# A change to a kernel

A Trainium2 kernel in raw Bass. Each change is traced through the code before it is run; then its result is given, and at the end why.

## The inputs

From the reference program:

~~~python
D_MODEL = 1024
BATCH = 1
SEQ = 1024
DEPTH = 1
DEC_BATCH = 8
DEC_SEQ = 16
PAST_LEN = 512
CHUNK = 64
RET_HEADS = 4
RET_DK = D_MODEL // RET_HEADS
RET_DV = D_MODEL // RET_HEADS
HG_DK = 128
HG_HEADS = D_MODEL // HG_DK
HG_DV = D_MODEL // HG_HEADS
HG_BLOCK = 16
D_FF = 4 * D_MODEL
ROPE_BASE = 10000.0
EPS = 1e-6
RET_QK = RET_HEADS * RET_DK
RET_V = RET_HEADS * RET_DV
HG_QK = HG_HEADS * HG_DK
HG_V = HG_HEADS * HG_DV
IN_SIZES = (RET_QK, RET_QK, RET_V, RET_V, HG_QK, HG_QK, HG_V, HG_V, D_MODEL, D_MODEL)
D_IN = RET_QK * 2 + RET_V * 2 + HG_QK * 2 + HG_V * 2 + D_MODEL * 2
kernel_name = 'retnet_hgrn2_gated_parallel_stream'
_drawn_inputs = setup_inputs
def setup_inputs(seed: int = 0) -> dict:
    key = jax.random.key(seed)
    ks = jax.random.split(key, 16)
    f32 = jnp.float32
    nrm = lambda k, shape, s: jax.random.normal(k, shape, f32) * s
    return {
        'x_prompt': nrm(ks[0], (BATCH, SEQ, D_MODEL), 1.0),
        'x_sample': nrm(ks[1], (DEC_BATCH, DEC_SEQ, D_MODEL), 1.0),
        'state_ret': nrm(ks[2], (DEPTH, DEC_BATCH, RET_HEADS, RET_DK, RET_DV), 0.5),
        'state_hgrn': nrm(ks[3], (DEPTH, DEC_BATCH, HG_HEADS, HG_DK, HG_DV), 0.5),
        'lb_logits': nrm(ks[4], (DEPTH + 1, HG_QK), 0.5),
        'w_in': nrm(ks[5], (DEPTH, D_MODEL, D_IN), D_MODEL ** -0.5),
        'w_a': nrm(ks[6], (DEPTH, RET_V, D_MODEL), RET_V ** -0.5),
        'w_b': nrm(ks[7], (DEPTH, HG_V, D_MODEL), HG_V ** -0.5),
        'w_out': nrm(ks[8], (DEPTH, D_MODEL, D_MODEL), D_MODEL ** -0.5),
        'w_up': nrm(ks[9], (DEPTH, D_MODEL, D_FF), D_MODEL ** -0.5),
        'w_down': nrm(ks[10], (DEPTH, D_FF, D_MODEL), D_FF ** -0.5),
        'g_pre_mix': 1.0 + nrm(ks[11], (DEPTH, D_MODEL), 0.05),
        'g_post_mix': 1.0 + nrm(ks[12], (DEPTH, D_MODEL), 0.05),
        'g_pre_ffn': 1.0 + nrm(ks[13], (DEPTH, D_MODEL), 0.05),
        'g_post_ffn': 1.0 + nrm(ks[14], (DEPTH, D_MODEL), 0.05),
    }
def setup_inputs(seed=0):
    import zlib
    import numpy as np
    out = dict(_drawn_inputs(seed))
    spreads = {}
    factors = {}
    for name, (base, spread) in spreads.items():
        noise = np.random.default_rng([zlib.crc32(name.encode()), seed]).standard_normal(out[name].shape)
        drawn = base * np.exp(spread * noise) if base else spread * noise
        out[name] = __import__('jax').numpy.asarray(drawn.astype(out[name].dtype))
    for name, factor in factors.items():
        out[name] = (out[name] * factor).astype(out[name].dtype)
    return out
~~~

## The kernel

This version passes the check below. Parts that the changes do not touch are left out, as marked.

~~~python
import concourse.bass as bass
from concourse import mybir
from contextlib import ExitStack
F32 = mybir.dt.float32
F32R = mybir.dt.float32r
U32 = mybir.dt.uint32
ALU = mybir.AluOpType
ACT = mybir.ActivationFunctionType
P = 128
D = 1024
KT = D // P
TP = 1024
NS, TS = 8, 16
T = TP + NS * TS
NT = T // P
NTP = TP // P
CH = T // 3
NC = 3
TPC = NT // NC
RH, RD = 4, 256
HH, HD = 8, 128
FF = 4 * D
DIN = 10 * D
LEV = 7
LEVS = 4
PAST = 512
EPS = 1e-6
RET_SLOTS = 8 * NC
HG_BLOCKS = 5
HG_SLOTS = HG_BLOCKS * NC
RA = 8
HA = 3
R_NORM = (12, 15, 18)
H_NORM = (8, 11, 13)
class Chain:
    def __init__(self, eng, sem):
        self.eng, self.sem, self.n = eng, sem, 0
    def __call__(self, ins):
        self.n += 1
        ins.then_inc(self.sem, 1)
        self.eng.wait_ge(self.sem, self.n)
    def reset(self):
        self.eng.sem_clear(self.sem)
        self.n = 0
def program(nc, a, o, scr):
    ctx = ExitStack()
    with ctx:
        def sem(name):
            return ctx.enter_context(nc.semaphore(name))
        def sb(name, shape, dt=F32, stack=ctx):
            return stack.enter_context(nc.sbuf_tensor(name, shape, dt))
# ... lines 52 to 54 left out
        OF = [sb(f"OF{i}", [P, D], F32, pf) for i in range(2)]
        pf.close()
        XH, XL = sb("XH", [P, KT, T], F32R), sb("XL", [P, KT, T], F32R)
        WRAW = [sb(f"WRAW{i}", [P, 1024]) for i in range(2)]
        WHI = [sb(f"WHI{i}", [P, KT, P], F32R) for i in range(2)]
        WLO = [sb(f"WLO{i}", [P, KT, P], F32R) for i in range(2)]
# ... lines 61 to 63 left out
        LB = sb("LB", [P, 2, HH])
        LBM = sb("LBM", [P, HH])
        LBC = sb("LBC", [P, 2, HH])
# ... lines 67 to 71 left out
        psum = [ctx.enter_context(nc.psum_tensor(f"bank{i}", [P, 512], F32)) for i in range(8)]
        PT, PSC, PRB, PO, PST = psum[3], psum[4], psum[5], psum[6], psum[7]
        p0 = ExitStack()
        XR = [sb(f"XR{i}", [P, D], F32, p0) for i in range(NT)]
        HR = [sb(f"HR{i}", [P, D], F32, p0) for i in range(2)]
        TM = [sb(f"TM{i}", [P, 4, P], F32, p0) for i in range(2)]
        SQJ = sb("SQJ", [P, D], F32, p0)
        p0.close()
        pa = ExitStack()
        ZST = [sb(f"ZST{i}", [P, T], F32, pa) for i in range(2)]
        KVT = [sb(f"KVT{i}", [P, 2, 256], F32, pa) for i in range(2)]
        ATT = [sb(f"ATT{i}", [P, P], F32, pa) for i in range(2)]
        SQ = sb("SQ", [P, 2, CH], F32, pa)
        SG = sb("SG", [P, 2, CH], F32, pa)
        MS = sb("MS", [P, TPC], F32, pa)
        RST = sb("RST", [P, TPC], F32, pa)
        DG = sb("DG", [P, TPC, P], F32, pa)
        UB = sb("UB", [P, 2, CH], F32, pa)
        ones = sb("ones", [P, P], F32, pa)
        MK = sb("MK", [P, LEV, 64], U32, pa)
        RM = sb("RM", [P, NS], F32, pa)
        pr = ExitStack()
        ZQ = sb("ZQ", [P, 2, T], F32, pr)
        ZK = sb("ZK", [P, 2, T], F32, pr)
        ZV = sb("ZV", [P, 2, T], F32, pr)
        ZG = [sb(f"ZG{i}", [P, 2, CH], F32, pr) for i in range(2)]
        QR = sb("QR", [P, 2, T], F32, pr)
        KR = sb("KR", [P, 2, T], F32, pr)
        QX = ZQ
        RTMP = sb("RTMP", [P, 2, CH], F32, pr)
        PTMP = sb("PTMP", [P, 2, CH], F32, pr)
        CS = sb("CS", [P, 2, T], F32, pr)
        HC = sb("HC", [P, 4 * P + 12], F32, pr)
        XI = HC[:, 0:2 * P].rearrange("p (a n) -> p a n", a=2)
        DM = HC[:, 2 * P:4 * P].rearrange("p (a n) -> p a n", a=2)
        ZETA, G128, G16 = (HC[:, 4 * P + i:4 * P + i + 1] for i in range(3))
        SR = sb("SR", [P, 2, RD], F32, pr)
        S8B = sb("S8B", [P, 4, 2, RD], F32, pr)
        S8A = ZK[:, :, :].rearrange("p a t -> p (a t)")[:, 0:4 * 2 * RD].rearrange("p (b d e) -> p b d e", b=4, d=2)
# ... lines 111 to 113 left out
        HZ = [sb(f"HZ{i}", [P, T], F32, ph) for i in range(4)]
        FG = HZ[1]
        KK, PP, RR = (sb(n, [P, T], F32, ph) for n in ("KK", "PP", "RR"))
        QP, KRH = (sb(n, [P, T], F32, ph) for n in ("QP", "KRH"))
        OH = QP
        QE = [sb(f"QE{i}", [P, LEV, CH // 2], F32, ph) for i in range(2)]
        KE = [sb(f"KE{i}", [P, LEV, CH], F32, ph) for i in range(2)]
        FT = sb("FT", [P, CH], F32, ph)
        SH = sb("SH", [P, HD], F32, ph)
        SH8 = sb("SH8", [P, NS, HD], F32, ph)
        KM8 = [(SQ, SG, UB)[b // 3][:, 1, (b % 3) * HD:(b % 3 + 1) * HD] for b in range(NS)]
        URAW = sb("URAW", [P, CH], F32, ph)
        UA = [[HZ[k // NC][:, k % NC * CH:(k % NC + 1) * CH] for k in range(KT - 1)] + [URAW[:, :]]] + \
# ... lines 127 to 130 left out
        MIX = sb("MIX", [P, KT, T], F32, pb)
# ... lines 132 to 135 left out
        MG = [sb(f"MG{i}", [P, T], F32, pb) for i in range(2)]
# ... lines 137 to 139 left out
        WOH, WOL = sb("WOH", [P, KT, D], F32R, pd), sb("WOL", [P, KT, D], F32R, pd)
# ... lines 141 to 147 left out
        GB = sb("GB", [P, D], F32, pd2)
        pd2.close()
        pe_ = ExitStack()
        UH, UL = sb("UH", [P, 4, T], F32R, pe_), sb("UL", [P, 4, T], F32R, pe_)
        ACC = sb("ACC", [P, NT, D], F32, pe_)
        WDH, WDL = sb("WDH", [P, 4, D], F32R, pe_), sb("WDL", [P, 4, D], F32R, pe_)
# ... lines 154 to 158 left out
        mm = sem("mm")
# ... lines 160 to 185 left out
        R, H = Heads("r"), Heads("h")
# ... lines 187 to 202 left out
        NRB = 10 * KT
        NB1 = NRB + 2 * KT
        W_OUT = NB1
        W_FFN = W_OUT + KT
        def half(n):
            return n // 2, n % 2
        def z_block(n):
            if n < 32:
                h, j = divmod(n, 8)
                return (j // 2) * D + h * RD + (j % 2) * P, n
            if n < 40:
                h, j = divmod(n - 32, 4)
                return (4 + j) * D + h * HD, n
            i, j = divmod(n - 40, HG_BLOCKS)
            if i < 6 and j < 4:
                return (4 + j) * D + (i + 2) * HD, 40 + 4 * i + j
            mi = i if i < 6 else 6 + (n - 70)
            return 8 * D + mi * P, 64 + mi
        def w_item(n):
            return n if n < NRB + KT else 2 * n - NRB - KT
        def w_row(k):
            return w_item(NRB + KT + k) + 1
        def w_src(w):
            if w < NRB:
                c = z_block(w)[0]
                return a["w_in"][0, :, c:c + P].rearrange("(k p) n -> p k n", p=P)
            if w < NRB + KT:
                c = (w - NRB) * P
                return a["w_a"][0, :, c:c + P].rearrange("(k p) n -> p k n", p=P)
            for k in range(KT):
                if w == w_row(k):
                    return a["w_out"][0, k * P:(k + 1) * P, :].rearrange("p (k n) -> p k n", n=P)
                if w == w_item(NRB + KT + k):
                    return a["w_b"][0, :, k * P:(k + 1) * P].rearrange("(k p) n -> p k n", p=P)
        def as_block(t):
            return t[:, :].rearrange("p (k n) -> p k n", k=KT)
        def row_bank(t, q):
            return psum[((7, 3) if t == 0 else (0, 1) if t % 2 else (2, 7))[q]]
        def plain(x):
            return x.bitcast(F32)
        def y_store(sp, t):
            sp.wait_ge(y_ok, t + 1)
            dst = o["y_p"][0, t * P:(t + 1) * P, :] if t < NTP else o["y_s"].rearrange("b t d -> (b t) d")
            sp.dma_start(dst, OF[t % 2][:, :]).then_inc(y_st[t % 2], 16)
        def ret_done(e):
            e.wait_ge(R.u_st, 16 * 3 * RH + 16)
            e.wait_ge(R.sr_st, 16 * RH + 16)
            for s in R.s8_st:
                e.wait_ge(s, 32 * RH + 16)
        def hg_done(e):
            e.wait_ge(H.u_st, 16 * 3 * HH + 16)
            e.wait_ge(H.sr_st, 16 * HH + 16)
            e.wait_ge(H.s8_st[0], 16 * HH + 16)
            for q in range(2):
                e.wait_ge(z_st[q], 16 * NRB // 2)
        block = ctx.enter_context(nc.Block())
        @block.sync
        def _(sp):
            def load_w(w):
                m, p = half(w)
                if w >= 2:
                    sp.wait_ge(w_lo, w - 1)
                sp.dma_start(as_block(WRAW[p]), w_src(w)).then_inc(w_raw[p], 16)
            def store_z(n):
                m, p = half(n)
                sp.wait_ge(ev, NC * n + NC)
                sp.dma_start(zs[z_block(n)[1]], ZST[p][:, :]).then_inc(z_st[p], 16)
            def z_stored(n):
                for q in (n, n - 1):
                    if q >= 0:
                        sp.wait_ge(z_st[q % 2], 16 * (q // 2 + 1))
            def rows(tt, dst, s):
                src = a["x_prompt"][0, tt * P:(tt + 1) * P, :] if tt < NTP else \
                    a["x_sample"].rearrange("b t d -> (b t) d")
                sp.dma_start(dst[:, :], src).then_inc(s, 16)
            def store_u(h, c):
                sp.wait_ge(H.u_ok, 3 * h + c + 2)
                sp.dma_start(us[KT + h, :, c * CH:(c + 1) * CH], UB[:, 0, :]).then_inc(H.u_st, 16)
# ... lines 281 to 300 left out
            for h in range(RH):
                for j in range(8):
# ... lines 303 to 305 left out
                    if j == 0:
                        z_stored(n - 1)
                        if h:
                            sp.wait_ge(R.o_ev, 9 * h + 1)
                            sp.wait_ge(R.u_ok, 3 * h + 1)
                            sp.wait_ge(R.st_ev, 16 * h + 1)
                        z = zs[8 * h:8 * h + 8].rearrange("(g e) p t -> g p e t", e=2)
                        sp.dma_start(HC[:, :], a["c_ret"][h]).then_inc(R.in_[3], 16)
# ... lines 314 to 320 left out
                        for d in range(2):
                            sp.dma_start(S8B[:, :, d, :], a["state_ret"][0, 4:8, h, d * P:(d + 1) * P, :]
                                         .rearrange("b p e -> p b e")).then_inc(R.s8_in[1], 16)
                        for c in range(2):
                            sp.dma_start(ZG[c][:, :, :], z[3][:, :, c * CH:(c + 1) * CH]).then_inc(R.g_in[c], 16)
                    if j == 2:
                        sp.wait_ge(R.k_ok, h + 1)
                        sp.wait_ge(R.q_ok, h + 1)
                        for d in range(2):
                            sp.dma_start(S8A[:, :, d, :], a["state_ret"][0, 0:4, h, d * P:(d + 1) * P, :]
                                         .rearrange("b p e -> p b e")).then_inc(R.s8_in[0], 16)
                    for c in range(NC):
                        if j == (4, 5, 7)[c]:
# ... lines 334 to 337 left out
                            sp.dma_start(us[2 * h:2 * h + 2, :, c * CH:(c + 1) * CH].rearrange("e p t -> p e t"),
                                         UB[:, :, :]).then_inc(R.u_st, 16)
                sp.wait_ge(R.st_ev, 16 * h + 9)
                sp.dma_start(o["ret_p"][0, 0, h].rearrange("(d p) e -> p d e", p=P), SR[:, :, :]).then_inc(R.sr_st, 16)
                sp.wait_ge(R.st_ev, 16 * h + 17)
                for g, t8 in enumerate((S8A, S8B[:, :, :, :])):
                    for d in range(2):
                        sp.dma_start(o["ret_s"][0, 4 * g:4 * g + 4, h, d * P:(d + 1) * P, :]
                                     .rearrange("b p e -> p b e"), t8[:, :, d, :]).then_inc(R.s8_st[g], 16)
            def load_q(h):
                for i in (1, 0, 2):
                    sp.dma_start(HZ[i][:, :], zs[32 + 4 * h + i]).then_inc(H.in_[i], 16)
            def load_ua():
                for i in range(2):
                    sp.dma_start(HZ[i][:, :].rearrange("p (k t) -> p k t", k=NC),
                                 us[NC * i:NC * i + NC, :, 0:CH].rearrange("k p t -> p k t")).then_inc(ua_in[0], 16)
                for k in (KT - 2, KT - 1):
                    sp.dma_start(UA[0][k], us[k, :, 0:CH]).then_inc(ua_in[0], 16)
                for c in (1, 2):
                    cs = slice(c * CH, (c + 1) * CH)
                    sp.dma_start(KE[c - 1][:, :, :], us[0:LEV, :, cs].rearrange("k p t -> p k t")).then_inc(ua_in[c], 16)
                    sp.dma_start(UA[c][LEV], us[LEV, :, cs]).then_inc(ua_in[c], 16)
# ... lines 360 to 362 left out
            for h in range(HH):
                for j in range(HG_BLOCKS):
# ... lines 365 to 367 left out
                    if j == 0:
# ... lines 369 to 373 left out
                        sp.dma_start(SH8[:, :, :], a["state_hgrn"][0, :, h].rearrange("b p e -> p b e"))\
                            .then_inc(H.s8_in[0], 16)
                    if j == HG_BLOCKS - 1:
                        sp.wait_ge(H.att, 9 * h + 10)
                        if h < HH - 1:
                            load_q(h + 1)
# ... lines 380 to 384 left out
                store_u(h, 2)
                sp.wait_ge(H.st_ev, 16 * h + 9)
                sp.dma_start(o["hg_p"][0, 0, h], SH[:, :]).then_inc(H.sr_st, 16)
                sp.wait_ge(H.st_ev, 16 * h + 17)
                sp.dma_start(o["hg_s"][0, :, h].rearrange("b p e -> p b e"), SH8[:, :, :]).then_inc(H.s8_st[0], 16)
            store_z(NRB - 1)
# ... lines 391 to 435 left out
            mlp_w(FF // 512 - 1, True)
            sp.wait_ge(mm, NC * NB1 + 12 * (FF // 512))
            for i in range(2):
                sp.wait_ge(x1_st[i], 16 * ((NT + 1 - i) // 2))
# ... lines 440 to 452 left out
        def _(pe):
            def norm_transpose(tt, src):
                b = 3 + 2 * (tt % 2)
                pe.wait_ge(n_hr, tt + 1)
                for g in range(2):
                    if tt >= 2:
                        pe.wait_ge(n_tm, 2 * (tt - 2) + g + 1)
                    for i in range(4):
                        k = 4 * g + i
                        last = pe.transpose(psum[b + g][:, i * P:(i + 1) * P], src[:, k * P:(k + 1) * P], ident[:, :])
                    last.then_inc(n_tp, 1)
            def gemm(n, m, p, c, first=False, w=None, part=range(KT)):
                if c == 0:
                    pe.wait_ge(w_lo, (n if w is None else w) + 1)
                if not first:
                    pe.wait_ge(ev, NC * (n - 1) + c + 1)
                s = slice(c * CH, (c + 1) * CH)
                for k in part:
                    pe.matmul(psum[c][:, 0:CH], WHI[p][:, k, :], XH[:, k, s], start=(k == 0), stop=False)
                    pe.matmul(psum[c][:, 0:CH], WHI[p][:, k, :], XL[:, k, s], start=False, stop=False)
                    last = pe.matmul(psum[c][:, 0:CH], WLO[p][:, k, :], XH[:, k, s], start=False, stop=(k == KT - 1))
                if part[-1] == KT - 1:
                    last.then_inc(mm, 1)
            for s in (R.rb, H.rb, R.st_full, H.st_full):
                pe.sem_inc(s, 1)
            pe.wait_ge(c_in, 48)
            for tt in range(NT):
                norm_transpose(tt, HR[tt % 2])
                if tt in (3, 6):
                    pe.wait_ge(n_xh, 2 * tt)
                    pe.wait_ge(n_xl, 2 * tt)
                    gemm(0, 0, 0, tt // 3 - 1, first=True, part=range(0, KT // 2))
# ... lines 485 to 495 left out
            def ret_a(h, t):
                s = slice(t * P, (t + 1) * P)
                if t == 0:
                    pe.wait_ge(R.in_[2], 16 * h + 16)
                    pe.wait_ge(R.q_ok, h + 1)
                    pe.wait_ge(R.k_ok, h + 1)
                    pe.wait_ge(R.kz8, 8 * h + 1)
                pe.wait_ge(R.kv, 9 * h + t + 1)
                for e in range(2):
                    pe.transpose(PT[:, e * P:(e + 1) * P], ZV[:, e, s], ident[:, :])
                for e in range(2):
                    last = pe.transpose(PT[:, (2 + e) * P:(3 + e) * P], KR[:, e, s], ident[:, :])
                last.then_inc(R.t_full, 1)
                pe.wait_ge(R.att, 9 * h + t + 1)
                pe.matmul(PSC[:, 0:P], KR[:, 0, s], QR[:, 0, s], start=True, stop=False)
                pe.matmul(PSC[:, 0:P], KR[:, 1, s], QR[:, 1, s], start=False, stop=True).then_inc(R.sc, 1)
            def ret_b(h, t):
                s = slice(t * P, (t + 1) * P)
                kv, at = KVT[t % 2], ATT[t % 2]
                pe.wait_ge(R.kv, 9 * h + t + 2)
                pe.wait_ge(R.att, 9 * h + t + 2)
                pe.wait_ge(R.o_ev, 9 * h + t + 1)
                pe.wait_ge(R.st_ev, 16 * h + t + 1)
                if t == NT - 1:
                    pe.wait_ge(R.s8_in[0], 32 * h + 32)
                    pe.wait_ge(R.s8_in[1], 32 * h + 32)
                for e in range(2):
                    es = slice(e * P, (e + 1) * P)
                    last = pe.matmul(PO[:, es], kv[:, 0, es], at[:, :], start=(e == 0), stop=(t == 0), skip_group_check=True)
                    if 0 < t < NT - 1:
                        for d in range(2):
                            last = pe.matmul(PO[:, es], SR[:, d, es], QX[:, d, s], start=False, stop=(d == 1), skip_group_check=True)
                    if t == NT - 1:
                        for b in range(NS):
                            st = S8A[:, b, :, :] if b < 4 else S8B[:, b - 4, :, :]
                            for d in range(2):
                                last = pe.matmul(PO[:, e * P + b * TS:e * P + (b + 1) * TS], st[:, d, es],
                                                 QX[:, d, TP + b * TS:TP + (b + 1) * TS],
                                                 start=False, stop=(b == NS - 1 and d == 1), skip_group_check=True)
                last.then_inc(R.o_full, 1)
                if t < NT - 1:
                    for d in range(2):
                        last = pe.matmul(PST[:, d * RD:(d + 1) * RD], kv[:, 1, d * P:(d + 1) * P], kv[:, 0, :],
                                         start=(d == 0), stop=(d == 1), skip_group_check=True)
                    last.then_inc(R.st_full, 1)
                    return
                for b in range(NS):
                    bank = (PST, PRB)[b % 2]
                    pe.wait_ge(R.kz8, 8 * h + b + 2)
                    if b == 1:
                        pe.wait_ge(R.w_ok, 3 * h + 3)
                    if b >= 2:
                        pe.wait_ge(R.st_ev, 16 * h + 8 + b)
                    for d in range(2):
                        last = pe.matmul(bank[:, d * RD:(d + 1) * RD], KZ8[b % 2][:, d * P:(d + 1) * P], kv[:, 0, :],
                                         start=(d == 0), stop=(d == 1), skip_group_check=True)
                    last.then_inc(R.st_full, 1)
            def head_sum(K, h, c, ne):
                pe.wait_ge(K.sq, 3 * h + c + 1)
                pe.wait_ge(K.w_ok, 3 * h + c + 1)
                if c == 2:
                    pe.wait_ge(K.st_ev, 16 * h + 17)
                for r in range(TPC):
                    for e in range(ne):
                        last = pe.matmul(PRB[:, r:r + 1], SQ[:, e, r * P:(r + 1) * P], ones[:, 0:1],
                                         start=(e == 0), stop=(e == ne - 1))
                last.then_inc(K.rb, 1)
            def head_spread(K, h, c):
                pe.wait_ge(K.dg, 3 * h + c + 1)
                pe.matmul(PRB[:, 0:CH], ones[:, :], DG[:, :, :].rearrange("p r t -> p (r t)"),
                          start=True, stop=True).then_inc(K.rbb, 1)
            with pe.Fori(0, RH) as h:
                for s in range(RET_SLOTS):
                    j, c = divmod(s, NC)
                    gemm(8 + 8 * h + j, 4 + 4 * h + j // 2, j % 2, c)
                    for i in range(NC):
                        if s == R_NORM[i]:
                            head_sum(R, h, i, 2)
                        if s == R_NORM[i] + 1:
                            head_spread(R, h, i)
                    for t in range(NT):
                        if s == RA + t:
                            ret_a(h, t)
                        if s == RA + 1 + t:
                            ret_b(h, t)
            def hg_a(h, t):
                s = slice(t * P, (t + 1) * P)
                c, r = divmod(t, TPC)
                if t == 0:
                    pe.wait_ge(H.in_[2], 16 * h + 16)
                    pe.wait_ge(H.fk, h + 1)
                    pe.wait_ge(H.kz8, 8 * h + 1)
                if r == 0:
                    pe.wait_ge(H.q_ok, 3 * h + c + 1)
                    pe.wait_ge(H.k_ok, 3 * h + c + 1)
                pe.wait_ge(H.kv, 9 * h + t + 1)
                pe.wait_ge(H.att, 9 * h + t + 1)
                pe.transpose(PT[:, 0:P], HZ[2][:, s], ident[:, :])
                tr = pe.transpose(PT[:, P:2 * P], KRH[:, s], ident[:, :])
                if t == NT - 1:
                    tr.then_inc(H.t_full, 1)
                last = pe.matmul(PSC[:, 0:P], KK[:, s], HZ[0][:, s], start=True, stop=True, skip_group_check=True)
                kt = slice(r * P, (r + 1) * P)
                qt = slice(r * 64, (r + 1) * 64)
                for l in range(min(6, LEV if t < NT - 1 else LEVS)):
                    last = pe.matmul(PSC[:, P + 64 * l:P + 64 * (l + 1)], KE[c % 2][:, l, kt], QE[c % 2][:, l, qt],
                                     start=True, stop=True, skip_group_check=True)
                last.then_inc(H.sc, 1)
                if t < NT - 1:
                    last = pe.matmul(PT[:, 2 * P:2 * P + 64], KE[c % 2][:, 6, kt], QE[c % 2][:, 6, qt], start=True, stop=True)
                    last.then_inc(H.t_full, 1)
            def hg_b(h, t):
                s = slice(t * P, (t + 1) * P)
                kv, at = KVT[t % 2], ATT[t % 2]
                pe.wait_ge(H.kv, 9 * h + t + 2)
                pe.wait_ge(H.att, 9 * h + t + 2)
                pe.wait_ge(H.o_ev, 9 * h + t + 1)
                pe.wait_ge(H.st_ev, 16 * h + t + 1)
                if t == NT - 1:
                    pe.wait_ge(H.s8_in[0], 16 * h + 16)
                last = pe.matmul(PO[:, 0:P], kv[:, 0, 0:P], at[:, :], start=True, stop=(t == 0), skip_group_check=True)
                if 0 < t < NT - 1:
                    last = pe.matmul(PO[:, 0:P], SH[:, :], QP[:, s], start=False, stop=True, skip_group_check=True)
                if t == NT - 1:
                    for b in range(NS):
                        last = pe.matmul(PO[:, b * TS:(b + 1) * TS], SH8[:, b, :], QP[:, TP + b * TS:TP + (b + 1) * TS],
                                         start=False, stop=(b == NS - 1), skip_group_check=True)
                last.then_inc(H.o_full, 1)
                if t < NT - 1:
                    pe.matmul(PST[:, 0:P], kv[:, 1, 0:P], kv[:, 0, 0:P], start=True, stop=True).then_inc(H.st_full, 1)
                    return
                pe.wait_ge(H.kz8, 8 * h + 9)
                for b in range(NS):
# ... lines 629 to 632 left out
                    if b % 4 == 3:
                        last.then_inc(H.st_full, 1)
            pe.wait_ge(R.kv, 9 * RH + 1)
            pe.wait_ge(R.kz8, 8 * RH + 1)
            pe.wait_ge(R.att, 9 * RH + 1)
            pe.wait_ge(R.o_ev, 9 * RH + 1)
            pe.wait_ge(R.st_ev, 16 * RH + 1)
            pe.wait_ge(R.w_ok, 3 * RH + 1)
            def hg_pair(i):
# ... lines 642 to 675 left out
            def up(g, b, c):
                s = slice(c * CH, (c + 1) * CH)
                for k in range(KT):
                    pe.matmul(psum[c][:, 0:CH], WHI[b % 2][:, k, :], XH[:, k, s], start=(k == 0), stop=False)
                    pe.matmul(psum[c][:, 0:CH], WHI[b % 2][:, k, :], XL[:, k, s], start=False, stop=False)
                    last = pe.matmul(psum[c][:, 0:CH], WLO[b % 2][:, k, :], XH[:, k, s], start=False, stop=(k == KT - 1))
                last.then_inc(mm, 1)
            pe.wait_ge(w_lo, W_OUT + KT)
            pe.wait_ge(H.kv, 9 * HH + 1)
            pe.wait_ge(H.kz8, 8 * HH + 1)
            pe.wait_ge(H.att, 9 * HH + 1)
            pe.wait_ge(H.o_ev, 9 * HH + 1)
            pe.wait_ge(H.st_ev, 16 * HH + 1)
            pe.wait_ge(H.w_ok, 3 * HH + 1)
            for t in range(NT + 2):
# ... lines 691 to 719 left out
            pe.wait_ge(d_x1, NT)
            def mlp(g, first):
                for b in range(4):
                    pe.wait_ge(w_lo, W_FFN + 8 * g + 2 * b + 1)
# ... lines 724 to 749 left out
        def _(act):
            ch = Chain(act, act_ch)
            def copy(dst, src):
                return act.activation(dst, src, ACT.Copy)
            def whi(w, p, m, src, dst, free=None):
                act.wait_ge(w_raw[p], 16 * m + 16)
                if free is not None:
                    act.wait_ge(mm, free)
                copy(dst, src).then_inc(w_hi, 1)
            def whi_block(n, m, p, free=True):
                whi(n, p, m, as_block(WRAW[p]), WHI[p][:, :, :], 3 * n - 3 if free else None)
            def evac(n, m, p, c, first=False):
                act.wait_ge(mm, NC * n + c + 1)
                if c == 0 and not first:
                    act.wait_ge(z_st[p], 16 * m)
                copy(ZST[p][:, c * CH:(c + 1) * CH], psum[c][:, 0:CH]).then_inc(ev, 1)
            def norm_sq(tt, src, junk):
                if tt:
                    act.wait_ge(n_ss, tt)
                act.activation(junk[:, :], src[:, :], ACT.Square, accum_out=ssc[:, tt:tt + 1]).then_inc(n_ss, 1)
            def norm_xh(tt, tm, t):
                for g in range(2):
                    act.wait_ge(n_tm, 2 * tt + g + 1)
                    copy(XH[:, 4 * g:4 * g + 4, t * P:(t + 1) * P], tm[g][:, :, :]).then_inc(n_xh, 1)
            def first_sq(tt):
                act.wait_ge(x_in[tt], 16)
                norm_sq(tt, XR[tt], SQJ)
# ... lines 777 to 795 left out
            def block_slot(n, m, p, c):
                if c == 0:
                    mn, pn = (m, 1) if p == 0 else (m + 1, 0)
                    whi_block(n + 1, mn, pn)
                evac(n, m, p, c)
# ... lines 801 to 810 left out
            def kv_ret(h, t):
                act.wait_ge(R.t_full, 9 * h + t + 1)
                act.wait_ge(R.st_full, 16 * h + (t if t >= 2 else 1))
                if t == 0:
                    act.wait_ge(R.in_[3], 16 * h + 16)
                if t < NT - 1:
                    copy(KVT[t % 2][:, 0, :], PT[:, 0:RD])
                    act.activation(KVT[t % 2][:, 1, :], PT[:, RD:2 * RD], ACT.Copy, scale=ZETA).then_inc(R.kv, 1)
                else:
                    copy(KVT[t % 2][:, 0, :], PT[:, 0:RD]).then_inc(R.kv, 1)
            def kz_ret(h):
                for b in range(NS):
                    if b >= 2:
                        act.wait_ge(R.st_full, 16 * h + 8 + b)
                    act.activation(KZ8[b % 2][:, :], PT[:, RD:2 * RD], ACT.Copy,
                                   scale=HC[:, 4 * P + 3 + b:4 * P + 4 + b]).then_inc(R.kz8, 1)
            def head_sq(K, h, c, ne, src, gate, g_in, g_v):
                act.wait_ge(K.o_ev, 9 * h + TPC * c + TPC + 1)
                act.wait_ge(K.rb, 3 * h + c + 1)
                act.activation(SQ[:, 0:ne, :], src, ACT.Square).then_inc(K.sq, 1)
                act.wait_ge(g_in, g_v)
                act.wait_ge(K.u_ok, 3 * h + c + 1)
                act.activation(SG[:, 0:ne, :], gate, ACT.Sigmoid).then_inc(K.sg, 1)
            with act.Fori(0, RH) as h:
                for s in range(RET_SLOTS):
                    j, c = divmod(s, NC)
                    block_slot(8 + 8 * h + j, 4 + 4 * h + j // 2, j % 2, c)
                    for t in range(NT):
                        if s == RA + t:
                            kv_ret(h, t)
                        if s == RA + 1 + t:
                            act.wait_ge(R.o_full, 9 * h + t + 1)
                            copy(QX[:, :, t * P:(t + 1) * P],
                                 PO[:, 0:RD].rearrange("p (e t) -> p e t", e=2)).then_inc(R.o_ev, 1)
                            if t == NT - 1:
                                kz_ret(h)
                    for i in range(NC):
                        if s == R_NORM[i] - 1:
                            g_v = 32 * h + (16, 16, 32)[i]
                            if i == 1:
                                g_v = 16 * h + 16
                            head_sq(R, h, i, 2, QX[:, :, i * CH:(i + 1) * CH], ZG[i % 2][:, :, :], R.g_in[i % 2], g_v)
            ret_done(act)
            def kv_hg(h, t):
                act.wait_ge(H.t_full, 9 * h + t + 1)
                act.wait_ge(H.st_full, 10 * h + (t if t >= 2 else 1))
                if t < NT - 1:
                    copy(KVT[t % 2][:, :, 0:P], PT[:, 0:2 * P].rearrange("p (a d) -> p a d", a=2)).then_inc(H.kv, 1)
                else:
                    copy(KVT[t % 2][:, 0, 0:P], PT[:, 0:P]).then_inc(H.kv, 1)
            def kz_hg(h):
                for b in range(NS):
                    act.activation(KM8[b], PT[:, P:2 * P], ACT.Copy, scale=RM[:, b:b + 1]).then_inc(H.kz8, 1)
            act.wait_ge(c_in2, 48)
            def forget(h):
                act.wait_ge(H.in_[1], 16 * h + 16)
                act.activation(FG[:, :], HZ[1][:, :], ACT.Sigmoid).then_inc(H.f_ok, 1)
            def piece(i):
                c, k = divmod(i % (3 * KT), KT)
                cs = slice(c * CH, (c + 1) * CH)
                if i < 3 * KT:
                    act.wait_ge(ua_in[c], 32 if c else 64)
                    copy(XH[:, k, cs], UA[c][k]).then_inc(sp_hi, 1)
                else:
                    act.wait_ge(ur1_in[k], 16)
                    copy(XH[:, k, cs], UR1[:, k, cs]).then_inc(sp_hi, 1)
            def hg_pair(i, last):
                for u in range(2):
                    h = 2 * i + u
                    end = last and u == 1
                    for s in range(HG_SLOTS):
# ... lines 882 to 890 left out
                        if s > HA and s - HA - 1 < NT:
                            t = s - HA - 1
                            act.wait_ge(H.o_full, 9 * h + t + 1)
                            copy(OH[:, t * P:(t + 1) * P], PO[:, 0:P]).then_inc(H.o_ev, 1)
                        for x in range(NC):
                            if s == H_NORM[x] - 1:
# ... lines 897 to 908 left out
            def split_next(n):
                w = w_item(n + 1)
                whi(w, w % 2, w // 2, as_block(WRAW[w % 2]), WHI[(n + 1) % 2][:, :, :], 3 * n)
            split_next(NRB)
            for k in range(2 * KT):
# ... lines 914 to 923 left out
                if k == KT - 1:
                    for c in range(NC):
                        act.wait_ge(mm, NC * n + c + 1)
                        for x in range(KT):
                            piece(3 * KT + KT * c + x)
# ... lines 929 to 952 left out
            NG = FF // 512
            act.wait_ge(n_xl, 4 * NT)
            act.wait_ge(w_lo, W_FFN + 1)
            def mlp(g, last):
                w0 = W_FFN + 1 + 8 * g
                def split(i):
                    q = (W_FFN + 1 + i) % 2
                    m = (W_FFN + 1 + i) // 2 + 4 * g
                    if i % 2 == 0:
                        if i == 0:
                            act.wait_ge(dn, 18 * g + 1)
                        whi(w0 + i, q, m, WRAW[q][:, :], WDH[:, i // 2, :])
                    else:
                        b = (i // 2 + 1) % 4
                        whi(w0 + i, q, m, as_block(WRAW[q]), WHI[b % 2][:, :, :],
                            NC * (NB1 + 4 * g + i // 2))
                for b in range(4):
                    for c in range(NC):
# ... lines 971 to 974 left out
                        x = NC * b + c
                        act.wait_ge(mm, NC * NB1 + 12 * g + x + 1)
                        if x >= 2:
                            act.wait_ge(f_t2, 12 * g + x - 1)
# ... lines 979 to 986 left out
            mlp(NG - 1, True)
            act.wait_ge(mm, NC * NB1 + 12 * NG)
            for t in range(NT):
                act.wait_ge(dn_ev, 18 * (NG - 1) + 2 * t + 3)
# ... lines 991 to 994 left out
        def _(dve):
            ch = Chain(dve, dve_ch)
            def wlo(w, src, hi, lo):
                dve.wait_ge(w_hi, w + 1)
                dve.tensor_tensor(lo, src, plain(hi), ALU.subtract).then_inc(w_lo, 1)
            def wlo_block(n, p):
                wlo(n, as_block(WRAW[p]), WHI[p][:, :, :], WLO[p][:, :, :])
            def norm_ms(tt):
                dve.wait_ge(n_ss, tt + 1)
                dve.tensor_scalar(msc[:, tt:tt + 1], ssc[:, tt:tt + 1], 1.0 / D, EPS, ALU.mult, ALU.add).then_inc(n_ms, 1)
            def norm_row(tt, src, dst):
                dve.wait_ge(n_rs, tt + 1)
                if tt >= 2:
                    dve.wait_ge(n_tp, 2 * (tt - 2) + 2)
                dve.tensor_scalar(dst[:, :], src[:, :], rsc[:, tt:tt + 1], None, ALU.mult).then_inc(n_hr, 1)
            def norm_cols(tt, tm, which, t):
                b = 3 + 2 * (tt % 2)
# ... lines 1012 to 1051 left out
            def norm_sum(K, h, c, width):
                dve.wait_ge(K.rb, 3 * h + c + 2)
                dve.tensor_scalar(MS[:, :], PRB[:, 0:TPC], 1.0 / width, EPS, ALU.mult, ALU.add).then_inc(K.ms, 1)
                dve.wait_ge(K.rs, 3 * h + c + 1)
                dve.tensor_tensor(DG[:, :, :], ident[:, :].unsqueeze(1).to_broadcast([P, TPC, P]),
                                  RST[:, :].unsqueeze(2).to_broadcast([P, TPC, P]), ALU.mult).then_inc(K.dg, 1)
            def gated(K, h, c, ne, src):
                dve.wait_ge(K.gt, 3 * h + c + 1)
                dve.wait_ge(K.rbb, 3 * h + c + 1)
                dve.tensor_tensor(SG[:, 0:ne, :], SG[:, 0:ne, :],
                                  PRB[:, 0:CH].unsqueeze(1).to_broadcast([P, ne, CH]), ALU.mult).then_inc(K.w_ok, 1)
                dve.wait_ge(K.w_ok, 3 * h + c + 2)
                dve.wait_ge(K.u_st, 48 * h + 16 * c + 16)
                dve.tensor_tensor(UB[:, 0:ne, :], SG[:, 0:ne, :], src, ALU.mult).then_inc(K.u_ok, 1)
# ... lines 1066 to 1081 left out
            def rotate_k0(c):
                s = slice(c * CH, (c + 1) * CH)
                dve.tensor_tensor(RTMP[:, 0, :], ZK[:, 0, s], CS[:, 0, s], ALU.mult)
                ch(dve.tensor_tensor(RTMP[:, 1, :], ZK[:, 1, s], CS[:, 1, s], ALU.mult))
                ch(dve.tensor_tensor(KR[:, 0, s], RTMP[:, 0, :], RTMP[:, 1, :], ALU.subtract))
            dve.wait_ge(c_in2, 48)
            with dve.Fori(0, RH) as h:
                for s in range(RET_SLOTS):
# ... lines 1090 to 1108 left out
                    for t in range(NT):
                        if s == RA + t:
                            dve.wait_ge(R.sc, 9 * h + t + 1)
                            dve.wait_ge(R.st_full, 16 * h + (t if t >= 2 else 1))
                            dve.tensor_tensor(ATT[t % 2][:, :], PSC[:, 0:P], DM[:, t // NTP, :], ALU.mult).then_inc(R.att, 1)
                        if s == RA + 1 + t and t < NT - 1:
                            dve.wait_ge(R.st_full, 16 * h + t + 2)
                            pst = PST[:, :].rearrange("p (d e) -> p d e", d=2)
                            if t == 0:
                                dve.wait_ge(R.sr_st, 16 * h + 16)
                                dve.tensor_copy(SR[:, :, :], pst).then_inc(R.st_ev, 1)
                            else:
                                dve.wait_ge(R.st_ev, 16 * h + t + 1)
                                dve.scalar_tensor_tensor(SR[:, :, :], SR[:, :, :], G128, pst, ALU.mult, ALU.add)\
                                   .then_inc(R.st_ev, 1)
                        if s == RA + 1 + t and t == NT - 1:
                            dve.wait_ge(R.s8_in[0], 32 * h + 32)
                            dve.wait_ge(R.s8_in[1], 32 * h + 32)
                            for b in range(NS):
                                st = S8A[:, b, :, :] if b < 4 else S8B[:, b - 4, :, :]
                                dve.wait_ge(R.st_full, 16 * h + b + 10)
                                dve.scalar_tensor_tensor(st, st, G16, (PST, PRB)[b % 2][:, :].rearrange(
                                    "p (d e) -> p d e", d=2), ALU.mult, ALU.add).then_inc(R.st_ev, 1)
                ch.reset()
            def prep_q(h, c, part):
                s = slice(c * CH, (c + 1) * CH)
                if part == 0:
# ... lines 1136 to 1163 left out
            def forget(h):
                dve.wait_ge(H.f_ok, h + 1)
                ch(dve.tensor_scalar(FG[:, :], FG[:, :], LBC[:, 1, bass.ds(h, 1)], LBC[:, 0, bass.ds(h, 1)],
                                     ALU.mult, ALU.add))
                ch(dve.tensor_scalar(KK[:, :], FG[:, :], -1.0, 1.0, ALU.mult, ALU.add))
                dve.sem_inc(H.fk, 1)
                dve.wait_ge(H.in_[0], 16 * h + 16)
            def piece(i):
                dve.wait_ge(sp_hi, i + 1)
                c, k = divmod(i % (3 * KT), KT)
                cs = slice(c * CH, (c + 1) * CH)
                src = UA[c][k] if i < 3 * KT else UR1[:, k, cs]
                dve.tensor_tensor(XL[:, k, cs], src, plain(XH[:, k, cs]), ALU.subtract).then_inc(sp_lo, 1)
# ... lines 1177 to 1236 left out
            def split_next(n):
                w, p = w_item(n + 1), (n + 1) % 2
                wlo(w, as_block(WRAW[w % 2]), WHI[p][:, :, :], WLO[p][:, :, :])
# ... lines 1240 to 1288 left out
            NG = FF // 512
            dve.sem_inc(dn_ev, 1)
            def finish(t):
                dve.wait_ge(y_ss, t + 1)
                dve.tensor_scalar(yms[:, t:t + 1], yss[:, t:t + 1], 1.0 / D, EPS, ALU.mult, ALU.add).then_inc(y_ms, 1)
                dve.wait_ge(y_rs, t + 1)
                if t >= 2:
                    dve.wait_ge(y_st[t % 2], 16 * (t // 2))
                dve.wait_ge(x1_in[t % 2], 16 * (t // 2 + 1))
                dve.wait_ge(gb_in, 32)
                ch(dve.scalar_tensor_tensor(OF[t % 2][:, :], ACC[:, t, :], yrs[:, t:t + 1], GF[:, :], ALU.mult, ALU.mult))
                dve.tensor_tensor(OF[t % 2][:, :], OF[t % 2][:, :], X1F[t % 2][:, :], ALU.add).then_inc(y_ok, 1)
            def mlp(g, last):
                w0 = W_FFN + 1 + 8 * g
                def split(i):
                    q = (W_FFN + 1 + i) % 2
                    if i % 2 == 0:
                        wlo(w0 + i, WRAW[q][:, :], WDH[:, i // 2, :], WDL[:, i // 2, :])
                    else:
                        b = (i // 2 + 1) % 4
                        wlo(w0 + i, as_block(WRAW[q]), WHI[b % 2][:, :, :], WLO[b % 2][:, :, :])
# ... lines 1310 to 1341 left out
            def rsqrt(dst, src, n=1):
                e = mhalf[:, :] if n == 1 else mhalf[:, :].to_broadcast([P, n])
                return pool.tensor_tensor(dst, src, e, ALU.pow)
# ... lines 1345 to 1348 left out
            def gate(K, h, c, ne, g):
                pool.wait_ge(K.sg, 3 * h + c + 1)
                pool.tensor_tensor(SG[:, 0:ne, :], SG[:, 0:ne, :], g, ALU.mult).then_inc(K.gt, 1)
                pool.wait_ge(K.ms, 3 * h + c + 2)
                if c:
                    pool.wait_ge(K.dg, 3 * h + c)
                rsqrt(RST[:, :], MS[:, :], TPC).then_inc(K.rs, 1)
# ... lines 1356 to 1397 left out
            def hg_head(h, last):
                prep_k(h, 1)
                pool.wait_ge(H.att, 9 * h + 4)
                prep_k(h, 2)
                for c in range(NC):
                    gate(H, h, c, 1, HZ[3][:, c * CH:(c + 1) * CH].unsqueeze(1))
                if not last:
                    pool.wait_ge(H.fk, h + 2)
                    pool.wait_ge(H.att, 9 * h + 10)
                    prep_k(h + 1, 0)
                ch.reset()
# ... lines 1409 to 1430 left out
_INS = ["x_prompt", "x_sample", "state_ret", "state_hgrn", "w_in", "w_a", "w_b", "w_out", "w_up", "w_down",
        "g_post_mix", "g_post_ffn"]
_OUTS = [("y_p", (1, TP, D)), ("y_s", (NS, TS, D)), ("ret_p", (1, 1, RH, RD, RD)), ("hg_p", (1, 1, HH, HD, HD)),
# ... lines 1434 to 1462 left out
def kernel(**inputs):
# ... lines 1464 to 1474 left out
    for name, x in data.items():
        arrays[f"in_{name}"] = x
        a[name] = nc.dram_tensor(f"in_{name}", x.shape, _mybir.dt.from_np(x.dtype), kind="ExternalInput").ap()
    for name, shape in _OUTS:
        o[name] = nc.dram_tensor(f"out_{name}", shape, _mybir.dt.float32, kind="ExternalOutput").ap()
    scr = {n: nc.dram_tensor(f"scratch_{n}", s, _mybir.dt.float32, kind="Internal").ap()
# ... lines 1481 to 1485 left out
~~~

## The check

Each version is built for the chip and then run in the instruction-level simulator with its race detector on. The run must end, and the outputs must be finite and agree with the reference within bounds. A version can fail by a data race, a semaphore race, a deadlock, NaN or inf, wrong values, a read of memory that it has not written, or a refusal by the build. The simulator fills memory that was never written with NaN and refuses most reads of bytes that still belong to an earlier tile. The race detector takes semaphore waits and drains, with what follows from them, as order. Queue order serves between TensorE's matmuls and transposes, except in the row-tile case below; on another engine it does not order a compute instruction's write after an earlier compute instruction's read, whatever the distance. It also counts as data races, when nothing orders them, two engines on one PSUM bank and 32-partition quadrant, reads included; two matmuls from different row tiles of one tiling mode into one bank and quadrant; and two Pool instructions in which different Q7 cores both read or both write the same 16 partitions, the cores being counted from each operand's start partition. A wait on an engine's compute instruction covers its earlier compute instructions. Most reads of SBUF or PSUM bytes last written under another tensor's name are refused, padding included.

## Change 1, to the kernel above

~~~diff
--- before.py
+++ after.py
@@ -461,7 +461,7 @@
                         k = 4 * g + i
                         last = pe.transpose(psum[b + g][:, i * P:(i + 1) * P], src[:, k * P:(k + 1) * P], ident[:, :])
                     last.then_inc(n_tp, 1)
-            def gemm(n, m, p, c, first=False, w=None, part=range(KT)):
+            def gemm(n, m, p, c, first=False, w=None, part=range(KT), beside=None):
                 if c == 0:
                     pe.wait_ge(w_lo, (n if w is None else w) + 1)
                 if not first:
@@ -471,8 +471,10 @@
                     pe.matmul(psum[c][:, 0:CH], WHI[p][:, k, :], XH[:, k, s], start=(k == 0), stop=False)
                     pe.matmul(psum[c][:, 0:CH], WHI[p][:, k, :], XL[:, k, s], start=False, stop=False)
                     last = pe.matmul(psum[c][:, 0:CH], WLO[p][:, k, :], XH[:, k, s], start=False, stop=(k == KT - 1))
-                if part[-1] == KT - 1:
-                    last.then_inc(mm, 1)
+                    if k == KT - 1:
+                        last.then_inc(mm, 1)
+                    if beside:
+                        beside(k)
             for s in (R.rb, H.rb, R.st_full, H.st_full):
                 pe.sem_inc(s, 1)
             pe.wait_ge(c_in, 48)
@@ -516,30 +518,33 @@
                 pe.wait_ge(R.att, 9 * h + t + 2)
                 pe.wait_ge(R.o_ev, 9 * h + t + 1)
                 pe.wait_ge(R.st_ev, 16 * h + t + 1)
-                if t == NT - 1:
-                    pe.wait_ge(R.s8_in[0], 32 * h + 32)
-                    pe.wait_ge(R.s8_in[1], 32 * h + 32)
                 for e in range(2):
                     es = slice(e * P, (e + 1) * P)
                     last = pe.matmul(PO[:, es], kv[:, 0, es], at[:, :], start=(e == 0), stop=(t == 0), skip_group_check=True)
                     if 0 < t < NT - 1:
                         for d in range(2):
                             last = pe.matmul(PO[:, es], SR[:, d, es], QX[:, d, s], start=False, stop=(d == 1), skip_group_check=True)
-                    if t == NT - 1:
-                        for b in range(NS):
-                            st = S8A[:, b, :, :] if b < 4 else S8B[:, b - 4, :, :]
-                            for d in range(2):
-                                last = pe.matmul(PO[:, e * P + b * TS:e * P + (b + 1) * TS], st[:, d, es],
-                                                 QX[:, d, TP + b * TS:TP + (b + 1) * TS],
-                                                 start=False, stop=(b == NS - 1 and d == 1), skip_group_check=True)
                 last.then_inc(R.o_full, 1)
-                if t < NT - 1:
-                    for d in range(2):
-                        last = pe.matmul(PST[:, d * RD:(d + 1) * RD], kv[:, 1, d * P:(d + 1) * P], kv[:, 0, :],
-                                         start=(d == 0), stop=(d == 1), skip_group_check=True)
-                    last.then_inc(R.st_full, 1)
-                    return
+                for d in range(2):
+                    last = pe.matmul(PST[:, d * RD:(d + 1) * RD], kv[:, 1, d * P:(d + 1) * P], kv[:, 0, :],
+                                     start=(d == 0), stop=(d == 1), skip_group_check=True)
+                last.then_inc(R.st_full, 1)
+            def stream_out(h, b, e):
+                st = S8A[:, b, :, :] if b < 4 else S8B[:, b - 4, :, :]
+                if b == 0 and e == 0:
+                    pe.wait_ge(R.o_ev, 9 * h + NT)
+                    pe.wait_ge(R.s8_in[0], 32 * h + 32)
+                    pe.wait_ge(R.s8_in[1], 32 * h + 32)
+                for d in range(2):
+                    pe.matmul(PO[:, e * P + b * TS:e * P + (b + 1) * TS], st[:, d, e * P:(e + 1) * P],
+                              QX[:, d, TP + b * TS:TP + (b + 1) * TS], start=(b + d + e == 0), stop=False,
+                              skip_group_check=True)
+            def ret_b8(h):
+                kv, at = KVT[0], ATT[0]
+                pe.wait_ge(R.kv, 9 * h + NT + 1)
+                pe.wait_ge(R.st_ev, 16 * h + NT)
                 for b in range(NS):
+                    stream_out(h, b, 1)
                     bank = (PST, PRB)[b % 2]
                     pe.wait_ge(R.kz8, 8 * h + b + 2)
                     if b == 1:
@@ -550,6 +555,11 @@
                         last = pe.matmul(bank[:, d * RD:(d + 1) * RD], KZ8[b % 2][:, d * P:(d + 1) * P], kv[:, 0, :],
                                          start=(d == 0), stop=(d == 1), skip_group_check=True)
                     last.then_inc(R.st_full, 1)
+                pe.wait_ge(R.att, 9 * h + NT + 1)
+                for e in range(2):
+                    es = slice(e * P, (e + 1) * P)
+                    last = pe.matmul(PO[:, es], kv[:, 0, es], at[:, :], start=False, stop=True, skip_group_check=True)
+                last.then_inc(R.o_full, 1)
             def head_sum(K, h, c, ne):
                 pe.wait_ge(K.sq, 3 * h + c + 1)
                 pe.wait_ge(K.w_ok, 3 * h + c + 1)
@@ -567,7 +577,8 @@
             with pe.Fori(0, RH) as h:
                 for s in range(RET_SLOTS):
                     j, c = divmod(s, NC)
-                    gemm(8 + 8 * h + j, 4 + 4 * h + j // 2, j % 2, c)
+                    gemm(8 + 8 * h + j, 4 + 4 * h + j // 2, j % 2, c,
+                         beside=(lambda b: stream_out(h, b, 0)) if s == RA + NT else None)
                     for i in range(NC):
                         if s == R_NORM[i]:
                             head_sum(R, h, i, 2)
@@ -577,7 +588,7 @@
                         if s == RA + t:
                             ret_a(h, t)
                         if s == RA + 1 + t:
-                            ret_b(h, t)
+                            ret_b(h, t) if t < NT - 1 else ret_b8(h)
             def hg_a(h, t):
                 s = slice(t * P, (t + 1) * P)
                 c, r = divmod(t, TPC)
@@ -818,8 +829,8 @@
                     act.activation(KVT[t % 2][:, 1, :], PT[:, RD:2 * RD], ACT.Copy, scale=ZETA).then_inc(R.kv, 1)
                 else:
                     copy(KVT[t % 2][:, 0, :], PT[:, 0:RD]).then_inc(R.kv, 1)
-            def kz_ret(h):
-                for b in range(NS):
+            def kz_ret(h, streams):
+                for b in streams:
                     if b >= 2:
                         act.wait_ge(R.st_full, 16 * h + 8 + b)
                     act.activation(KZ8[b % 2][:, :], PT[:, RD:2 * RD], ACT.Copy,
@@ -839,11 +850,13 @@
                         if s == RA + t:
                             kv_ret(h, t)
                         if s == RA + 1 + t:
+                            if t == NT - 1:
+                                kz_ret(h, range(2, NS))
                             act.wait_ge(R.o_full, 9 * h + t + 1)
                             copy(QX[:, :, t * P:(t + 1) * P],
                                  PO[:, 0:RD].rearrange("p (e t) -> p e t", e=2)).then_inc(R.o_ev, 1)
-                            if t == NT - 1:
-                                kz_ret(h)
+                    if s == RA + NT - 1:
+                        kz_ret(h, range(2))
                     for i in range(NC):
                         if s == R_NORM[i] - 1:
                             g_v = 32 * h + (16, 16, 32)[i]
~~~

### Trace

1. Hunks, in order.
 - `gemm`: new `beside`. The `mm` increment moves inside the loop to `k == KT - 1`, and `beside(k)` follows each k.
 - `ret_b`: loses its t=8 branches and its `s8_in` waits. `stream_out(h, b, e)` (PO, S8A/S8B, QX, waits on `o_ev` and `s8_in`) and `ret_b8` (KVT[0], ATT[0], PST/PRB, KZ8, `st_full`, `o_full`) are new.
 - End of `ret_b8`: two `at` matmuls into PO, then `o_full`.
 - PE loop: slot s = RA+NT = 17 passes `beside`, and t=8 calls `ret_b8`.
 - `kz_ret(h, streams)`: streams 0-1 run at ACT slot 16, streams 2-7 at slot 17 before the `o_full` wait.

2. `gemm`. The other printed users have `part=range(KT)` or `range(0, KT // 2)`. The full range reaches k=7 once and increments once. The half range never reaches 7, as before. The increment sits on the WLO matmul of k=7, before `beside(7)`. At slot 17, c=2, so the gemm is in bank 2 and `stream_out` writes PO = bank 6. Two open accumulation groups in different banks do not clear each other's bits. ACT may evacuate bank 2 while PE writes bank 6, so there is no collision.

3. PO accumulation bits. `start=(b + d + e == 0)` is true only for b=0, d=0, e=0. The Trainium skill's PSUM page says such a matmul clears the bits of the whole 2 KiB bank in the quadrants it writes. With 128 output partitions that is all of bank 6. Then (b=0,d=1) adds on columns 0:16, (b=1,d=0) finds clear bits at 16:32 and overwrites, and (b=1,d=1) adds. For e=1 columns 128:256 are clear too: d=0 overwrites, d=1 adds. After b=7 all 256 columns carry bits, and the final `at` matmuls with `start=False` add over 0:128 and 128:256. Does another start into bank 6 fall between? Slot 17 has no `ret_b` for another t; head_sum and head_spread use PRB, at slots 12/13, 15/16 and 18/19. The sum is the old one in another order.

4. Is PO free at `stream_out(h,0,0)`? Before it PE waits `R.o_ev` for 9h+9. The old t=8 call waited 9h+t+1 = 9h+9, the same count: tiles 0 to 7 evacuated. Tile 7 is copied by ACT at slot 16, after `o_full` >= 9h+8. For h=0 the value is 9, for h=3 it is 36. PE is then inside the gemm of slot 17, and ACT's slot 16 needs only `mm` of slot 16 and earlier PE work. No cycle forms there.

5. Operands of the moved matmuls. S8A and S8B are under the same 32h+32 waits, placed before the first read of either. SP loads S8A at j=2 after `k_ok` and `q_ok`, which `ret_a(h,0)` at slot 8 also needs, so slot 17 does not wait on something later than itself. QX columns 1024:1152: does the lost earlier wait on `att` 9h+10 matter? `ret_a(h,0)` waits `q_ok`. In addition `o_ev` 9h+9 follows `ret_b(h,7)`, which waited `att` 9h+9. The code that fills QX (rotate_q and neighbours) is left out. ZQ and QX are prepared with chunk-sized scratch (`[P, 2, CH]`), and tile 6 of the same chunk 768:1152 was already read at slot 15. Printed lines show no writer between, and nothing more is assumed.

6. DVE updates the states in place: does it overwrite state b while PE still needs it? DVE waits `st_full` 16h+b+10. `st_full` starts at 1 and eight increments for t=0..7 give 16h+9, so the value 16h+10+b is the second outer-product matmul of stream b. On PE, `stream_out(h,b,0)` was in the gemm and `stream_out(h,b,1)` precedes that matmul. The skill's TensorE page says matmuls start and complete in program order, so the wait covers both reads. For b=3 DVE writes S8A[3] after 16h+13, while PE may be reading only b=4 or later.

7. Banks of the outer products. PST at b=0: `st_ev` 16h+9, that is tile 7's state read by DVE. PRB at b=1: `w_ok` 3h+3, kept. b=2 waits `st_ev` 16h+10 (stream 0 added); b=7 waits 16h+15 (stream 5 added, the last in PRB). Per head, `st_full` gets 8+8 = 16 and `o_full` gets 8+1 = 9, so the strides still hold.

8. `kz_ret` at slot 16. Within ACT's t loop at s=16, t=7 (the `o_full` wait and copy) runs first, then t=8 `kv_ret`, which waits `t_full` 9h+9; only then `kz_ret(h, range(2))`. So PT[:, 256:512] holds tile 8's transposed KR. PT is next written by `ret_a(h+1,0)` after `kz8` 8(h+1)+1, all eight scalings, or by the hgrn part after `kz8` 8·RH+1. KZ8[0] and KZ8[1] were last read by the previous head's streams 6 and 7; ACT has since waited on this head's `o_full`, a later PE instruction, so these writes are ordered. KZ8's own declaration is left out. HC's scales came under `in_[3]`, waited at t=0.

9. Does the new ACT order deadlock at slot 17? ACT: evacuate slot 17, then b=2 waits `st_full` 16h+10. PE stream 0 needs `kz8` 8h+2, already given at slot 16, and `kv` 9h+10, also slot 16. Stream 1 needs `kz8` 8h+3 (slot 16) and `w_ok` 3h+3. That last comes from the gate of chunk 1, whose `head_sq` ran on ACT at slot 14 and whose spread ran on PE at slot 16. Stream 2 needs `kz8` 8h+4, ACT's b=2, which waits on stream 0. In general ACT's b waits for stream b-2 and PE's b for ACT's b. The last, b=7, waits 16h+15 = stream 5. DVE's slot 17 needs only `s8_in` and `st_full` in the printed part. After stream 7 PE waits `att` 9h+10 (DVE slot 16), gives `o_full` 9h+9, and ACT copies. Before the change ACT gave `o_ev` ahead of the scalings; does anything in this stretch need that earlier `o_ev`? `head_sq(h,2)` is after the copy on ACT itself, and PE's `head_sum` of chunk 2 is slot 18. Closed.

10. The final `at` matmuls now follow the last `st_full`, so a wait on `st_full` no longer covers their reads of ATT[0] and KVT[0]. The next ATT[0] write, tile 0 of head h+1, waits `st_full` 16h+17, which is too early taken alone. It also waits `R.sc` 9(h+1)+1, signalled by `ret_a(h+1,0)` after `ret_b8(h)` on PE. KVT[0] is rewritten after `t_full` 9(h+1)+1, also later on PE. The hgrn part orders its own writes by `H.sc` and `H.t_full`. This closes on the `sc` wait.

11. Reuse at the head end. QX tile 8 is overwritten by ACT after `o_full`, the last PE reader. SP reloads ZQ and HC after `o_ev` 9(h+1)+1, `u_ok` and `st_ev` 16(h+1)+1; these follow every new read. S8A and S8B are stored after `st_ev` 16h+17, and `ret_done` waits for the stores and the last `u_st`, itself after `o_ev`. `head_sum` c=2 keeps `st_ev` 16h+17 before touching PRB.

12. Legality: the operands are those of the old t=8 branch, 16 columns of one bank, with `skip_group_check=True`. The lambda is called at once inside `gemm` and uses the loop register h as the other waits do.

13. Weighing. Counts, banks and bits agree. The riskiest access is the read of ATT[0] by the final matmuls after the last `st_full`, closed by `dve.wait_ge(R.sc, 9 * h + t + 1)`. Residual doubt lies in the left-out writers of QX and the declaration of KZ8. The forecast is a pass.

Verdict before the run: it passes the check (chance of passing: 87 in 100).

### Result

The version passed the check.

## Why change 1 passed

A near version failed with a data race:

~~~text
RaceCondition: Single-core race (core 0)
WRITE(ZK) without proper synchronization with prior op READ(ZK) which is PE instruction #1227, but this WRITE is only synchronized with PE instructions through #1226.
Prior Instruction I-2200 :  PE Matmult out=[dt.float32@bank6_set+128:[[512, 128], [1, 16]]] in=[dt.float32@ZQ_set+1024:[[2304, 128], [1, 16]], dt.float32@ZK_set+128:[[2304, 128], [1, 128]]] start_tensor_calc=False stop_tensor_calc=False tile_size=(128, 128) tile_position=(0, 0) 
[cut]
~~~

From that version to this one:

~~~diff
--- before.py
+++ after.py
@@ -545,4 +545,5 @@
                 pe.wait_ge(R.st_ev, 16 * h + NT)
                 for b in range(NS):
+                    stream_out(h, b, 1)
                     bank = (PST, PRB)[b % 2]
                     pe.wait_ge(R.kz8, 8 * h + b + 2)
@@ -555,5 +556,4 @@
                                          start=(d == 0), stop=(d == 1), skip_group_check=True)
                     last.then_inc(R.st_full, 1)
-                    stream_out(h, b, 1)
                 pe.wait_ge(R.att, 9 * h + NT + 1)
                 for e in range(2):
~~~

The place that the near version breaks is the in-place state update. DVE rewrites `st` after `dve.wait_ge(R.st_full, 16 * h + b + 10)`, and that count is reached by the second outer-product matmul of stream b: the count stands at 16h+9 after tiles 0 to 7, then each stream adds one. The wait therefore covers only PE work up to that matmul. The passing version puts `stream_out(h, b, 1)` before it, and the e=0 read sits earlier still, in the gemm of slot 17.

The near version called `stream_out(h, b, 1)` just after `last.then_inc(R.st_full, 1)`. Its message names a matmul that writes bank 6 from offset 128 and reads `ZK` at offset 128 and QX (`ZQ`) at 1024: that is b=0, d=0, e=1. The read is PE #1227, while the write to `ZK` (likely the DVE update of state 0) is ordered only through #1226, likely the b=0 outer product that gives `st_full`. Moving the call up puts the read under the same wait.

The rule comes from the check: a wait on an engine's compute instruction covers its earlier compute instructions, not later ones. The TensorE page's program-order completion agrees with it. The simulator's pass settles nothing about the chip; not run there.

The trace in hindsight. The forecast was right. Step 6 decided it: it asked whether DVE overwrites state b too early and closed on both reads preceding the matmul that reaches 16h+10+b, exactly what the near version lacks. The counts recheck: `o_ev` 9h+9, `w_ok` 3h+3, `kz8` 8h+2 for stream 0, `st_full` 16h+15 for ACT's b=7. Step 5 rested on the unseen writers of QX, step 8 on the unseen declaration of `KZ8`, step 10 on unseen hgrn lines for ATT, and step 11 on an unseen `ZQ` load. The pass settles those doubts for this run in the simulator, including the cross-engine order traced in step 9.

To carry over. When matmuls that read a buffer are moved around a matmul whose increment lets another engine overwrite that buffer in place, check that every such read is issued before the incrementing matmul.
